# A change to a kernel

A Trainium2 kernel in raw Bass. Each change is traced through the code before it is run; then its result is given, and at the end why.

## The inputs

From the reference program:

~~~python
D_MODEL = 2048
BATCH = 1
SEQ = 256
DEPTH = 1
HEAD_DIM = 128
N_HEADS_DIFF = 6
N_HEADS_MOBA = 4
N_HEADS_DIL = 6
N_SELF_HEADS = N_HEADS_DIFF + N_HEADS_MOBA + N_HEADS_DIL
W_DIFF = N_HEADS_DIFF * HEAD_DIM
W_MOBA = N_HEADS_MOBA * HEAD_DIM
W_DIL = N_HEADS_DIL * HEAD_DIM
MIX_WIDTH = W_DIFF + W_MOBA + W_DIL
DIFF_QK_DIM = HEAD_DIM // 2
Q_BLOCK = 128
MOBA_BLOCK = 256
MOBA_TOPK = 3
MOBA_Q_CHUNK = 64
DIL_PAIRS = ((128, 1), (512, 4), (2048, 16))
DIL_BLOCK = 128
N_BUCKETS = 32
REL_MAX_DIST = 2048
N_MEM = 256
N_MEM_HEADS = 4
MEM_WIDTH = N_MEM_HEADS * HEAD_DIM
D_FF = 5632
CONV_WIDTH = 3
NORM_EPS = 1e-6
NEG_INF = -1e30
MIX_WIDTH_2 = D_MODEL
NSA_HEADS = 8
NSA_KV_HEADS = 2
HEAD_DIM_2 = MIX_WIDTH_2 // 2 // NSA_HEADS
NSA_WIDTH = NSA_HEADS * HEAD_DIM_2
GQA_GROUP = NSA_HEADS // NSA_KV_HEADS
KV_WIDTH = NSA_KV_HEADS * HEAD_DIM_2
ROPE_DIM = HEAD_DIM_2 // 4
ROPE_THETA = 500000.0
CMP_LEN = 32
CMP_STRIDE = 16
CMP_HIDDEN = 2 * HEAD_DIM_2
SEL_LEN = 64
def setup_inputs(seed=0):
    out = dict(first_inputs(seed))
    for name, value in second_inputs(seed + 1).items():
        if name != "x":
            out[name + "_2"] = value
    return out
def setup_inputs(seed=0):
    import zlib
    import numpy as np
    out = dict(_drawn_inputs(seed))
    spreads = {}
    factors = {'g_mix': 2.874,
     'diff_subln': 4.049,
     'g_cross': 8.0,
     'g_mem': 8.0,
     'g_ffn': 3.803,
     'conv_b': 8.0,
     'ff1_pre_g_2': 4.503,
     'ff1_post_g_2': 6.37,
     'mix_pre_g_2': 3.498,
     'mix_post_g_2': 13.6,
     'cmp_pos_k_2': 8.0,
     'nsa_gate_b_2': 50.085,
     'conv_b_2': 3.144,
     'rg_b_a_2': 54.164,
     'rg_b_i_2': 40.398,
     'attn_out_g_2': 27.918,
     'rec_out_g_2': 27.885,
     'ff2_pre_g_2': 22.925,
     'ff2_post_g_2': 37.391,
     'ple_pre_g_2': 34.612,
     'ple_post_g_2': 25.516,
     'cmp_pos_v_2': 6.571}
    for name, (base, spread) in spreads.items():
        noise = np.random.default_rng([zlib.crc32(name.encode()), seed]).standard_normal(out[name].shape)
        drawn = base * np.exp(spread * noise) if base else spread * noise
        out[name] = __import__('jax').numpy.asarray(drawn.astype(out[name].dtype))
    for name, factor in factors.items():
        out[name] = (out[name] * factor).astype(out[name].dtype)
    return out
~~~

## The kernel

This version passes the check below. Parts that the changes do not touch are left out, as marked.

~~~python
import math
from contextlib import ExitStack
import numpy as np
import concourse.bass as bass
from concourse import mybir
F32 = mybir.dt.float32
F32R = mybir.dt.float32r
I32 = mybir.dt.int32
ALU = mybir.AluOpType
ACT = mybir.ActivationFunctionType
AX_X = mybir.AxisListType.X
P = 128
# ... lines 13 to 16 left out
FC = FF // P
# ... lines 18 to 38 left out
PHASES = [("w_in", 5, 8), ("w_in_b", 7, 8), ("w_out", 4, 8), ("w_ckv", 2, 8), ("w_cq", 1, 8), ("w_co", 4, 2),
          ("up", 22, 8), ("down", 4, 22), ("ff1_up", 22, 8), ("ff1_down", 4, 22),
          ("in_c", 1, 8), ("nsa", 9, 0), ("wo_a", 4, 4), ("wo_r", 4, 4),
          ("ff2_up", 22, 8), ("ff2_down", 4, 22), ("ple_gate", 4, 8), ("ple_proj", 4, 1)]
PH = {}
_u = _c = 0
for _name, _cbs, _upc in PHASES:
    PH[_name] = dict(name=_name, u0=_u, c0=_c, cbs=_cbs, upc=_upc)
# ... lines 47 to 144 left out
def program(nc, a, out):
    with ExitStack() as ctx:
# ... lines 147 to 165 left out
        HR = sb("HR", "h", [P, FC, 2, T], F32R)
# ... lines 167 to 171 left out
        S = sb("S", "s", [P, 2688])
# ... lines 173 to 177 left out
        acc = ctx.enter_context(nc.psum_tensor("acc", [P, 8, 512], F32))
# ... lines 179 to 183 left out
        t1_full, acc_free = sem("t1_full"), sem("acc_free")
# ... lines 185 to 227 left out
        def bank_of(g):
            return 4 * ((g + 1) % 2) if g < PH["in_c"]["c0"] else 4 * (g % 2)
        def t1_count(g):
            return g + 1 - (0 if g < 5 else 11 if g < 76 else 28)
        def stat_bank(ph):
            return (bank_of(ph["c0"]) + 4) % 8 + 3
# ... lines 234 to 242 left out
        NORMS = ["mix", "mem", "cross", "ffn", "final", "ff1_pre", "ff1_post", "mix_pre",
                 "attn", "rec", "mix_post", "ff2_pre", "ff2_post", "ple_pre", "ple_post"]
# ... lines 245 to 249 left out
        SRC = {n: 4 * i for i, n in enumerate(["ffn", "final", "ff1_pre", "mix_pre", "ff2_pre",
# ... lines 251 to 270 left out
        maps_of = [[m for m, (pp, _) in enumerate(maps) if pp == p] for p in range(16)]
# ... lines 272 to 305 left out
        T1R = sb("T1R", "t1", [P, 4, T], F32R)
        T2R = sb("T2R", "t2", [P, 4, T], F32R)
        XCH = [(T1R if c < 4 else T2R)[:, c % 4, :] for c in range(8)]
        XCL = [HR[:, c // 2, c % 2, :] for c in XC_LO]
        XC = HFc[:, OF + 8:OF + 16, :]
        LA = HFc[:, ZX:ZX + 8, :]
        IX = HF[:, CBR + 1616:CBR + 3664].rearrange("p (c t) -> p c t", t=T)
        A_ = OPF[:, 0:2048].rearrange("p (c t) -> p c t", t=T)
        SPC = [8, 16, 24, 32, 48]
        NSUM = [16, 40]
        block = ctx.enter_context(nc.Block())
        @block.sync
        def _(sp):
            def load_x(g):
                sp.dma_start(X[:, 4 * g:4 * g + 4, :], a["x"].rearrange("(c p) t -> p c t", p=P)[:, 4 * g:4 * g + 4, :])\
                  .then_inc(x_in[g], 16)
            def load(u, more, src):
                if u >= SLOTS:
                    sp.wait_ge(lo_done, more + (u - SLOTS + 1))
                s = u % SLOTS
                w = src.shape[-1]
                sp.dma_start(raw[:, s, :].rearrange("p (k n) -> p k n", n=w), src).then_inc(raw_full[s], 16)
            def stream(name, col, weight, rows=256, width=NB):
                ph = PH[name]
                def block(c, i):
                    for u in range(ph["upc"]):
                        w, first = weight(c), col(c, i)
                        if name == "w_in" and c == 0 and u < 4:
                            load_x(u)
                        src = w[u * rows:(u + 1) * rows, bass.ds(first, width)]
                        load(ph["u0"] + c * ph["upc"] + u, i * (2 * ph["upc"]),
                             src.rearrange("(k p) n -> p k n", p=P))
                run_blocks(sp, ph, block, peel=1 if name == "w_in" else 0)
            def plain(w, first=0):
                return (lambda c, i: i * (2 * NB) + (c * NB + first)), (lambda c: w)
            def pairs(g, u, first_u=0):
                return ((lambda c, i: i * NB + ((c // 2) * NB + (first_u if c % 2 else 0))),
                        (lambda c: u if c % 2 else g))
            stream("w_in", *plain(a["w_in"]))
            for s in range(56):
                cb, r = LATE_COLS[s // 8], s % 8
                load(PH["w_in_b"]["u0"] + s, 0,
                     a["w_in"][256 * r:256 * r + 256, NB * cb:NB * cb + NB].rearrange("(k p) n -> p k n", p=P))
            for s, (c, r) in enumerate(OUT_UNITS):
                load(PH["w_out"]["u0"] + s, 0,
                     a["w_out"][256 * r:256 * r + 256, NB * c:NB * c + NB].rearrange("(k p) n -> p k n", p=P))
            stream("w_ckv", *plain(a["w_ckv"]))
            stream("w_cq", *plain(a["w_cq"]))
            stream("w_co", *plain(a["w_co"]))
            stream("up", *pairs(a["w_up"], a["w_up"], FF))
            stream("down", *plain(a["w_down"]))
            stream("ff1_up", *pairs(a["ff1_w_gate_2"], a["ff1_w_up_2"]))
            stream("ff1_down", *plain(a["ff1_w_down_2"]))
            stream("in_c", *plain(a["w_in_2"], 1024))
            for s, unit in enumerate(STAGE):
                if unit[0] == "w":
                    _, _, col, u = unit
                    src = a["w_in_2"][256 * u:256 * u + 256, col:col + NB].rearrange("(k p) n -> p k n", p=P)
                elif unit[0] == "c":
                    src = a[("cmp_k_w1_2", "cmp_v_w1_2")[unit[1]]][512 * unit[2]:512 * unit[2] + 512, :]\
                        .rearrange("(l p) n -> p l n", p=P)
                elif unit[0] == "g":
                    src = a["w_in_2"][1024 * unit[1]:1024 * unit[1] + 1024, 2560:2560 + P].rearrange("(k p) n -> p k n", p=P)
                else:
                    src = a[("rg_w_a_2", "rg_w_i_2")[unit[1]]].rearrange("h i j -> i h j")
                load(PH["nsa"]["u0"] + s, 0, src)
            for name, row in (("wo_a", 0), ("wo_r", 1024)):
                for n in range(16):
                    c, u = n // 4, n % 4
                    load(PH[name]["u0"] + n, 0,
                         a["w_out_2"][row + 256 * u:row + 256 * u + 256, NB * c:NB * c + NB]
                         .rearrange("(k p) n -> p k n", p=P))
            stream("ff2_up", *pairs(a["ff2_w_gate_2"], a["ff2_w_up_2"]))
            stream("ff2_down", *plain(a["ff2_w_down_2"]))
            stream("ple_gate", *plain(a["w_ple_gate_2"]))
            stream("ple_proj", *plain(a["w_ple_proj_2"]))
            for g in range(4):
                sp.wait_ge(out_done, g + 1)
                sp.dma_start(out.rearrange("(c p) t -> p c t", p=P)[:, 4 * g:4 * g + 4, :],
                             X[:, 4 * g:4 * g + 4, :]).then_inc(out_stored, 16)
            sp.wait_ge(out_stored, 16 * 4)
        @block.tensor
        def _(pe):
            def stat(name, src, bank=7):
                pe.wait_ge(colsum_ready, N[name] + 1)
                pe.wait_ge(ones_set, 1)
# ... lines 392 to 397 stand in the diff
                chunks = 1024 // width
                def block(c, i):
                    g = ph["c0"] + c
                    if g == 1:
                        pe.wait_ge(rt_sb, 1)
                    if g >= 2:
                        pe.wait_ge(acc_free, i * 2 + (g - 1))
                    b = bank_of(g)
                    for u in range(ph["upc"]):
                        n = ph["u0"] + c * ph["upc"] + u
                        s = n % SLOTS
                        ready(u)
                        pe.wait_ge(lo_done, i * (2 * ph["upc"]) + (n + 1))
                        for k in range(chunks):
                            x = opr(chunks * u + k)
                            last = u == ph["upc"] - 1 and k == chunks - 1
                            first = u == 0 and k == 0
                            for t in range(tiles):
                                col = k * width + t * P
                                if t % 2 == 0 or first:
                                    pe.matmul(acc[:, b + t, :], wh[:, s, col:col + P], x,
                                              start=first, stop=False)
                                mm = pe.matmul(acc[:, b + t, 0:T], wl[:, s, col:col + P], x[:, 0, :],
                                               start=False, stop=last and t % 2 == 0)
                                if t % 2 == 1 and not first:
                                    mm = pe.matmul(acc[:, b + t, :], wh[:, s, col:col + P], x,
                                                   start=False, stop=last)
                        mm.then_inc(units_used, 1)
                    if norm and isinstance(i, int) and c == 0:
                        stat(norm, colsum, bank=stat_bank(ph))
                    if after:
                        after(c)
                run_blocks(pe, ph, block, peel=2 if after else 1 if norm else 0)
            def from_op(first, per_unit=2):
                return (lambda k: OPR[:, k, :, :]), (lambda u: pe.wait_ge(xs_lo, first + per_unit * (u + 1)))
            pe.wait_ge(tab_loaded, 48)
            pe.matmul(acc[0:16, 2, :], HF[0:32, 0:16], HF[0:32, 512:1024], start=True, stop=True).then_inc(rt_ps, 1)
            gemm("w_in", *from_op(XS["mix"]), norm="mix")
            pe.wait_ge(cst_loaded, 16)
            def unit(n, g, ks, first, last):
                s = n % SLOTS
                pe.wait_ge(lo_done, n + 1)
                for k in range(2):
                    for t in range(4):
                        col = k * NB + t * P
                        dst, w_hi, w_lo = shared_tile(g, t), wh[:, s, col:col + P], wl[:, s, col:col + P]
                        pe.matmul(dst, w_hi, ks[k][:, 0, :], start=first and k == 0 and t % 2 == 0, stop=False,
                                  skip_group_check=True)
                        pe.matmul(dst, w_hi, ks[k][:, 1, :], start=False, stop=False, skip_group_check=True)
                        mm = pe.matmul(dst, w_lo, ks[k][:, 0, :], start=False, stop=last and k == 1,
                                       skip_group_check=True)
                mm.then_inc(units_used, 1)
            def scores(p):
                h = HEADS[p]
                pe.wait_ge(a_q, p + 1)
                if p == 6:
                    pe.wait_ge(d_var, 3)
                for m in maps_of[p]:
                    if m >= 2:
                        pe.wait_ge(a_sb, m if p >= 6 else m - 1)
                    lo, hi = (64 * maps[m][1], 64 * maps[m][1] + 64) if h < 6 else (0, P)
                    q, k, b = Qrev[p % 2], HFc[:, KC[h], :], score_bank(m)
                    pe.matmul(acc[:, b, 0:256], q[lo:hi, 0:P], k[lo:hi, :], start=True, stop=True)
                    pe.matmul(acc[:, b, 256:384], q[lo:hi, P:T], k[lo:hi, 0:P],
                              start=True, stop=True).then_inc(a_s, 1)
                if 1 <= p < 6:
                    pe.wait_ge(a_pt, p)
                if p >= 1:
                    pe.wait_ge(v_nat, p)
                for kt in range(2):
                    mm = pe.transpose(turned_v(p)[:, kt * P:(kt + 1) * P],
                                      HFc[:, VC[h], kt * P:(kt + 1) * P], ident[:, :])
                mm.then_inc(v_tp, 1)
            def turn(p):
                pe.wait_ge(a_pn, p + 1)
                if p >= 1:
                    pe.wait_ge(a_pt, p)
                if p < 6:
                    pe.wait_ge(v_nat, p + 1)
                pe.transpose(acc[:, 6, 0:P], Pn[:, 0:P], ident[:, :])
# ... lines 478 to 489 left out
                          start=False, stop=True).then_inc(a_o, 1)
            def attention(step):
                p = place_of(step, lambda p: LAG[p] + 1)
                if p is not None:
                    values(p)
                p = place_of(step, lambda p: LAG[p])
                if p is not None:
                    turn(p)
                p = place_of(step, lambda p: 0)
                if p is not None:
                    scores(p)
                if step in (28, 31, 34):
                    j = (step - 28) // 3
                    pe.wait_ge(d_sq, j + 1)
                    pe.matmul(acc[:, 4 + j, :], ones[:, :], HF[:, DSQ + 512 * j:DSQ + 512 * (j + 1)],
                              start=True, stop=True).then_inc(d_ps, 1)
            for s in range(56):
                g, u = PH["w_in_b"]["c0"] + s // 8, s % 8
                if u == 0:
                    pe.wait_ge(acc_free, g - 1)
                unit(PH["w_in_b"]["u0"] + s, g, [OPR[:, 2 * u + k, :, :] for k in range(2)], u == 0, u == 7)
                attention(s)
            for s, (c, r) in enumerate(OUT_UNITS):
                g = PH["w_out"]["c0"] + c
                first, last = s in (0, 6, 16, 24), s in (13, 15, 23, 31)
                if first:
                    pe.wait_ge(acc_free, g - 1)
                pe.wait_ge(xs_lo, XS["attn1"] + (13 if r in (3, 4) else 9 if r >= 5 else 3))
                unit(PH["w_out"]["u0"] + s, g, [HR[:, OUT_AT[2 * r + k], :, :] for k in range(2)], first, last)
                attention(56 + s)
                if s == 25:
                    stat("mem", colsum)
            gemm("w_ckv", lambda k: OPR[:, k, :, :], lambda u: pe.wait_ge(xs_lo, XS["mem"] + 16))
            gemm("w_cq", lambda k: HR[:, k, :, :], lambda u: pe.wait_ge(xs_lo, XS["cross"] + 2 * (u + 1)))
            pe.wait_ge(acc_free, PH["w_cq"]["c0"])
            stat("cross", colsum, bank=stat_bank(PH["w_cq"]))
            pe.wait_ge(proj_out, 8)
            for n in range(2):
                for j in range(4):
                    h, kt = (4 * n + j) // 2, j % 2
                    mm = pe.transpose(acc[:, 6 + n, j * P:(j + 1) * P],
                                      HFc[:, MKV + 4 + h, kt * P:(kt + 1) * P], ident[:, :])
                mm.then_inc(m_vtp, 1)
            mv = HF[:, MV:MV + 1024].rearrange("p (h t d) -> p h t d", h=4, t=2)
            Pm = [S[:, 0:512], S[:, 512:1024]]
            PTm = [S[:, 1024:1536], S[:, 1536:2048]]
            def m_scores(h):
                if h >= 2:
                    pe.wait_ge(m_p, h - 1)
                for t in range(2):
                    mm = pe.matmul(acc[:, h % 2, t * T:(t + 1) * T], HFc[:, MQ + h, t * P:(t + 1) * P],
                                   HFc[:, MKV + h, :], start=True, stop=True)
                mm.then_inc(m_s, 1)
            def m_turn(h):
                pe.wait_ge(m_pn, h + 1)
                if h >= 2:
                    pe.wait_ge(m_pt, h - 1)
                for kt in range(2):
                    for t in range(2):
                        mm = pe.transpose(acc[:, 2 + h % 2, kt * T + t * P:kt * T + (t + 1) * P],
                                          Pm[h % 2][:, t * T + kt * P:t * T + (kt + 1) * P], ident[:, :])
                mm.then_inc(m_tp, 1)
            def m_values(h):
                pe.wait_ge(m_pt, h + 1)
                if h >= 2:
                    pe.wait_ge(xs_lo, XS["catt"] + h - 1)
                for kt in range(2):
                    mm = pe.matmul(acc[:, 4 + h % 2, 0:T], mv[:, h, kt, :], PTm[h % 2][:, kt * T:(kt + 1) * T],
                                   start=(kt == 0), stop=(kt == 1))
                mm.then_inc(m_o, 1)
            pe.wait_ge(m_vnat, 2)
            m_scores(0)
            for h in range(4):
                if h + 1 < 4:
                    m_scores(h + 1)
                m_turn(h)
                m_values(h)
            pe.wait_ge(xs_lo, XS["catt"] + 4)
            gemm("w_co", *from_op(XS["catt"]))
            def from_hidden(f):
# ... lines 570 to 579 stand in the diff
            vcn = HF[0:NCMP, NC + 30:NC + 286].rearrange("p (g d) -> p g d", g=2)
            vsw = HF[:, NV:NV + 1024].rearrange("p (b g t d) -> p b g t d", b=2, g=2, t=2)
            swap = HF[0:32, OF * T:OF * T + 32]
            def gate_unit(n, g, u):
                s = n % SLOTS
                pe.wait_ge(lo_done, n + 1)
                for k in range(8):
                    x, first, last = OPR[:, 8 * u + k, :, :], u == 0 and k == 0, u == 1 and k == 7
                    w_hi, w_lo, dst = wh[:, s, k * P:(k + 1) * P], wl[:, s, k * P:(k + 1) * P], shared_tile(g, 0)
                    pe.matmul(dst, w_hi, x[:, 0, :], start=first, stop=False, skip_group_check=True)
                    pe.matmul(dst, w_hi, x[:, 1, :], start=False, stop=False, skip_group_check=True)
                    mm = pe.matmul(dst, w_lo, x[:, 0, :], start=False, stop=last, skip_group_check=True)
                mm.then_inc(units_used, 1)
            def cmp_unit(n, c, u):
                s = n % SLOTS
                if u == 0:
                    pe.wait_ge(cb_lo, 2 - c)
                pe.wait_ge(lo_done, n + 1)
                for k in range(4):
                    l = 4 * u + k
                    bh = CBRT[:, 2 * c, l * 30:l * 30 + P]
                    bl = CBRT[:, 2 * c + 1, l * 30:l * 30 + P]
                    w_h, w_l = wh[:, s, k * T:(k + 1) * T], wl[:, s, k * T:(k + 1) * T]
                    pe.matmul(acc[:, 4 + c, 0:T], bh, w_h, start=(l == 0), stop=False)
                    pe.matmul(acc[:, 4 + c, 0:T], bl, w_h, start=False, stop=False)
                    mm = pe.matmul(acc[:, 4 + c, 0:T], bh, w_l, start=False, stop=(l == 31))
                mm.then_inc(units_used, 1)
            def gate_pairs(n, r):
                s = n % SLOTS
                pe.wait_ge(xc_lo, 8)
                pe.wait_ge(lo_done, n + 1)
                for j in range(4):
                    q = 4 * r + j
                    if q == 0:
                        pe.wait_ge(acc_free, g0 + 8)
                        pe.wait_ge(rope_rd, 7)
                    if q >= 3:
                        pe.wait_ge(r_sig, q - 2)
                    for t in range(2):
                        h = 2 * j + t
                        dst = acc[:, RG_BANKS[q], t * T:(t + 1) * T]
                        w_hi, w_lo = wh[:, s, h * P:(h + 1) * P], wl[:, s, h * P:(h + 1) * P]
                        pe.matmul(dst, w_hi, XCH[h], start=(t == 0), stop=False, skip_group_check=True)
                        pe.matmul(dst, w_hi, XCL[h], start=False, stop=False, skip_group_check=True)
                        mm = pe.matmul(dst, w_lo, XCH[h], start=False, stop=True, skip_group_check=True)
                    if j < 3:
                        mm.then_inc(r_ps, 1)
                mm.then_inc(units_used, 1)
            def n_scores(h):
                g = h // 4
                if h == 0:
                    pe.wait_ge(c_kv, 1)
                    pe.wait_ge(v_nat, 18)
                pe.wait_ge(rope_done, 5 if h < 4 else 6 if h < 6 else 7)
                if h >= 1:
                    pe.wait_ge(n_pt, h)
                q = HFc[:, h, :]
                for br, kc in ((0, 12 + g), (1, 16 + g)):
                    pe.matmul(acc[:, 4 + br, 0:P], q[:, 0:P], HFc[:, kc, 0:P], start=True, stop=True)
                    pe.matmul(acc[:, 4 + br, P:3 * P], q[:, P:T], HFc[:, kc, :], start=True, stop=True)
                for t in range(2):
                    mm = pe.matmul(acc[:, 4, 384 + NCMP * t:384 + NCMP * (t + 1)], q[:, t * P:(t + 1) * P],
                                   kTc[:, NCMP * g:NCMP * (g + 1)], start=True, stop=True)
                mm.then_inc(n_s, 1)
            def n_turn(h):
                pn = nsa_p[h % 2]
                pe.wait_ge(n_pn, h + 1)
                for br in range(2):
                    o = 416 * br
                    pe.transpose(acc[:, 4 + br, 0:P], pn[:, o:o + P], ident[:, :])
                    pe.transpose(acc[:, 4 + br, P:2 * P], pn[:, o + P:o + 2 * P], ident[:, :])
                    pe.transpose(acc[:, 4 + br, 2 * P:3 * P], pn[:, o + 2 * P:o + 3 * P], ident[:, :])
                for t in range(2):
                    mm = pe.transpose(acc[0:NCMP, 4 + t, 3 * P:4 * P],
                                      pn[:, 384 + NCMP * t:384 + NCMP * (t + 1)], ident[:, :])
                mm.then_inc(n_tp, 1)
            ptt = HF[:, NPT:NPT + 768].rearrange("p (b n) -> p b n", b=2)
            ptc = HF[0:NCMP, NPT + 768:NPT + 1024]
            def n_values(h):
                g = h // 4
# ... lines 660 to 669 left out
            def rope(step):
                if step in TURNS_OF_ROPE:
# ... lines 672 to 675 left out
                    else:
                        pe.wait_ge(acc_free, g0 + (0, 1, 1, 2, 3, 4, 4)[j])
# ... lines 678 to 688 left out
            def turn_values(b):
                if b == 0:
                    pe.wait_ge(rope_rd, 4)
                else:
                    pe.wait_ge(v_nat, 17)
                    pe.wait_ge(acc_free, g0 + 3)
                for j in range(4):
                    g, kt = j // 2, j % 2
                    mm = pe.transpose(acc[:, 7, j * P:(j + 1) * P],
                                      HFc[:, 14 + 4 * b + g, kt * P:(kt + 1) * P], ident[:, :])
                mm.then_inc(v_tp, 1)
            def compressed(step):
                if step == 47:
                    pe.wait_ge(v_nat, 18)
                    pe.wait_ge(c_gelu, 2)
                    for c in range(2):
                        for j in range(2):
                            mm = pe.transpose(acc[:, 7, (2 * c + j) * 30:(2 * c + j + 1) * 30],
                                              CHID[c][:, j * P:(j + 1) * P], ident[0:30, 0:30])
                    mm.then_inc(c_tp, 1)
                if step == 48:
                    pe.wait_ge(c_tps, 1)
                    pe.wait_ge(w2_loaded, 32)
                    for j in range(2):
                        pe.matmul(acc[:, 7, 0:30], W2[0][:, j * P:(j + 1) * P], CHIDT[:, 0, j, :],
                                  start=(j == 0), stop=(j == 1))
                    for g in range(2):
                        for j in range(2):
                            mm = pe.matmul(acc[0:NCMP, 7, P + g * P:P + (g + 1) * P],
                                           CHIDT[:, 1, j, NCMP * g:NCMP * (g + 1)],
                                           W2[1][:, j * P:(j + 1) * P], start=(j == 0), stop=(j == 1))
                    mm.then_inc(c_out, 1)
            for s, item in enumerate(STAGE):
                n = n0 + s
                if item[0] == "w":
                    _, e, _, u = item
                    first, last = u == (4 if e == 8 else 0), u == (3 if e == 8 else 7)
                    if first:
                        pe.wait_ge(acc_free, g0 + e - 1)
                    unit(n, g0 + e, [OPR[:, 2 * u + k, :, :] for k in range(2)], first, last)
                elif item[0] == "c":
                    cmp_unit(n, item[1], item[2])
                elif item[0] == "g":
                    if item[1] == 0:
                        pe.wait_ge(acc_free, g0 + 3)
                    gate_unit(n, g0 + 4, item[1])
                else:
                    gate_pairs(n, item[1])
                rope(s)
                if s in (25, 38):
                    turn_values((25, 38).index(s))
                compressed(s)
                if s == 50:
                    pe.wait_ge(c_kv, 1)
                    pe.wait_ge(gt_sig, 1)
                    for t in range(2):
                        mm = pe.transpose(acc[:, 7, 24 * t:24 * t + 24], HFc[0:24, ZG, t * P:(t + 1) * P],
                                          ident[0:24, 0:24])
                    mm.then_inc(gt_tp, 1)
                if s - 4 in NSTART:
                    n_values(NSTART.index(s - 4))
                if s - 3 in NSTART:
                    n_turn(NSTART.index(s - 3))
                if s in NSTART:
                    n_scores(NSTART.index(s))
            for n in range(16):
                c, u = n // 4, n % 4
                if u == 0:
                    pe.wait_ge(acc_free, PH["wo_a"]["c0"] + c - 1)
                pe.wait_ge(xs_lo, XS["nsa"] + 2 * u + 2)
                unit(PH["wo_a"]["u0"] + n, PH["wo_a"]["c0"] + c, [OPR[:, 8 + 2 * u + k, :, :] for k in range(2)],
                     u == 0, u == 3)
                if n == 1:
                    stat("attn", colsum)
            for n in range(16):
                c, u = n // 4, n % 4
                if u == 0:
                    pe.wait_ge(acc_free, PH["wo_r"]["c0"] + c - 1)
                pe.wait_ge(xs_lo, XS["nsa"] + 8 + 2 * u + 2)
                unit(PH["wo_r"]["u0"] + n, PH["wo_r"]["c0"] + c, [OPR[:, 2 * u + k, :, :] for k in range(2)],
# ... lines 769 to 778 stand in the diff
        @block.scalar
        def _(act):
            act.dma_start(vec[:, :], a["vec"]).then_inc(vec_loaded, 16)
            act.dma_start(SM[0:24, 56:57], a["gate_b"]).then_inc(gb_loaded, 16)
            act.dma_start(ident[:, :], a["cst"][:, 0:P]).then_inc(cst_loaded, 16)
            act.dma_start(HF[0:32, 0:16], a["table"]).then_inc(tab_loaded, 16)
            act.dma_start(HF[0:32, 512:1024], a["onehot"]).then_inc(tab_loaded, 16)
            act.dma_start(HF[0:16, 1024:1536], a["diag"]).then_inc(tab_loaded, 16)
            act.dma_start(T2[:, 0, :], a["lam"].rearrange("a n -> (a n)").partition_broadcast(P))\
               .then_inc(lam_loaded, 16)
            def split(u, i, upc=0):
                s = u % SLOTS
                act.wait_ge(raw_full[s], i * (2 * upc * 16 // SLOTS) + 16 * (u // SLOTS + 1))
                if u >= SLOTS:
                    act.wait_ge(units_used, i * (2 * upc) + (u - SLOTS + 1))
                act.activation(wh[:, s, :], raw[:, s, :], ACT.Copy).then_inc(hi_done, 1)
            def splits(ph, c, i, first=0, end=None):
                for u in range(first, end or ph["upc"]):
                    n = ph["u0"] + c * ph["upc"] + u + LEAD
                    if n < UNITS:
                        split(n, i, ph["upc"])
            def take(ph, c, i, tiles=4, used=None):
                g = ph["c0"] + c
                if used is None:
                    act.wait_ge(units_used, i * (2 * ph["upc"]) + (ph["u0"] + (c + 1) * ph["upc"]))
                else:
                    act.wait_ge(units_used, used)
                if g >= 1:
                    act.wait_ge(acc_free, i * 2 + g)
                b = bank_of(g)
                act.activation(T1[:, 0:tiles, :], acc[:, b:b + tiles, T:2 * T], ACT.Copy).then_inc(t1_full, 1)
            def gemm(name, after=lambda c, i: None, tiles=4, norm=None):
                ph = PH[name]
                def block(c, i):
                    if norm and isinstance(i, int) and c == 0:
                        std(norm)
                    else:
                        splits(ph, c, i)
                    take(ph, c, i, tiles)
                    after(c, i)
                run_blocks(act, ph, block, peel=1 if norm else 0)
            def std(name, dst=RSTD, factor=1.0):
                act.wait_ge(inv_ready, N[name] + 1)
                act.activation(dst[:, :], S[:, 2304:2304 + T], ACT.Sqrt, scale=factor * factor)\
                   .then_inc(rstd_ready, 1)
            def prep(src, gain, dst, norm=None, ph=None, sq=None):
                for c in range(DC):
                    if ph and c >= 6 and c % 2 == 0:
                        split(ph["u0"] + LEAD + c // 2 - 3, 0)
                    if norm == "cross" and c % 4 == 0:
                        act.wait_ge(acc_free, PH["w_out"]["c0"] + c // 4 + 1)
                    elif norm and c % 4 == 0:
                        act.wait_ge(ssq_src, SRC[norm] + c // 4 + 1)
                    act.activation(dst(c), src(c), ACT.Copy, scale=v(gain, c)).then_inc(xs_hi, 1)
                if ph:
                    for u in range(DC // 2 - 3, ph["upc"]):
                        split(ph["u0"] + LEAD + u, 0)
                        if sq:
                            square(sq, u - (DC // 2 - 3))
                    if sq:
                        square(sq, 3)
            def square(name, g):
                if g == 3:
                    act.wait_ge(sq_added, 3 * PRE[name] + 2)
                act.activation(SQ_AT[g], X[:, 4 * g:4 * g + 4, :].rearrange("p c t -> p (c t)"), ACT.Square)\
                   .then_inc(sq_done, 1)
            act.wait_ge(vec_loaded, 16)
            for u in range(DC // 2):
                if u % 2 == 0:
                    act.wait_ge(x_in[u // 2], 16)
                for c in (2 * u, 2 * u + 1):
                    act.activation(OPR[:, c, 0, :], X[:, c, :], ACT.Copy, scale=v("g_mix", c)).then_inc(xs_hi, 1)
                split(u, 0)
            act.wait_ge(rt_sb, 1)
            act.dma_start(rtab_dram.ap(), HF[0:16, 1536:2048]).then_inc(rt_out, 16)
            for u in range(DC // 2, DC // 2 + LEAD):
                split(u, 0)
                square("mix", u - DC // 2)
            act.wait_ge(lam_sum, 1)
            act.activation(SM[:, LAMS + 2:LAMS + 4], SM[:, LAMS:LAMS + 2], ACT.Exp).then_inc(lam_exp, 1)
# ... lines 859 to 866 left out
            def q_rev(p):
# ... lines 868 to 870 left out
                elif p == 6:
                    act.wait_ge(acc_free, PH["w_in_b"]["c0"] + 5)
                elif p == 12:
                    act.wait_ge(acc_free, PH["w_in_b"]["c0"] + 7)
# ... lines 875 to 893 left out
            def o_hi(p):
# ... lines 895 to 899 left out
                else:
                    act.activation(HR[:, OUT_AT[h], 0, :], src, ACT.Copy).then_inc(xs_hi, 1)
            def attention(step):
# ... lines 903 to 917 left out
                for j in range(3):
# ... lines 919 to 922 left out
                    if step == 32 + 3 * j:
                        act.wait_ge(d_mix, j + 1)
                        act.activation(HR[:, 2 * j:2 * j + 2, 0, :], sq.rearrange("p (c t) -> p c t", t=T), ACT.Copy)\
# ... lines 926 to 944 left out
            prep(lambda c: X[:, c, :], "g_cross", lambda c: HR[:, c, 0, :], "cross", PH["w_ckv"], "cross")
# ... lines 946 to 971 left out
            def ff_up(name, f, conv, norm):
                ph = PH[name]
                def pair(j, i):
# ... lines 975 to 997 left out
                    act.activation(HR[:, bass.ds(i * 4 + 4 * j, 4), 0, :], T2[:, :, :], ACT.Copy).then_inc(hid_hi, 1)
# ... lines 999 to 1003 left out
            std("final")
            prep(lambda c: X[:, c, :], "ff1_pre_g_2", lambda c: OPR[:, c, 0, :], "ff1_pre", PH["ff1_up"], "ff1_pre")
            ff_up("ff1_up", 1, False, "ff1_pre")
            gemm("ff1_down")
            std("ff1_post", factor=0.5)
            prep(lambda c: X[:, c, :], "mix_pre_g_2", lambda c: OPR[:, c, 0, :], "mix_pre", PH["in_c"], "mix_pre")
# ... lines 1010 to 1012 left out
            gemm("in_c", norm="mix_pre")
            n0, g0 = PH["nsa"]["u0"], PH["nsa"]["c0"]
# ... lines 1015 to 1051 left out
            for s in range(84):
# ... lines 1053 to 1075 left out
                if s == 49:
                    act.wait_ge(gb_loaded, 16)
                    act.wait_ge(acc_free, g0 + 5)
# ... lines 1079 to 1086 left out
                if s in CONV0:
                    act.wait_ge(acc_free, g0 + (6 if s < 60 else 7))
# ... lines 1089 to 1134 left out
            std("mix_post")
            prep(lambda c: X[:, c, :], "ff2_pre_g_2", lambda c: OPR[:, c, 0, :], "ff2_pre", PH["ff2_up"], "ff2_pre")
            ff_up("ff2_up", 2, False, "ff2_pre")
            gemm("ff2_down")
            std("ff2_post", factor=0.5)
            prep(lambda c: X[:, c, :], "ple_pre_g_2", lambda c: OPR[:, c, 0, :], "ple_pre", PH["ple_gate"], "ple_pre")
# ... lines 1141 to 1143 left out
            act.activation(HR[:, 8:10, 0, :], HF[:, 12288:12800].rearrange("p (c t) -> p c t", t=T),
# ... lines 1145 to 1149 left out
            gemm("ple_gate", gate_after, norm="ple_pre")
# ... lines 1151 to 1153 left out
        def _(dve):
# ... lines 1155 to 1167 left out
            def collect(ph, c, i, dst, tiles=4):
                g = ph["c0"] + c
                dve.wait_ge(t1_full, i * 2 + t1_count(g))
                b = bank_of(g)
                dve.tensor_tensor(dst, acc[:, b:b + tiles, 0:T], T1[:, 0:tiles, :], ALU.add).then_inc(acc_free, 1)
            def collected(ph, c, i):
                dve.wait_ge(acc_free, i * 2 + (ph["c0"] + c + 1))
            def gemm(name, evac, norm=None):
                ph = PH[name]
                def block(c, i):
                    if norm and isinstance(i, int) and c == 0:
                        fold(norm)
                        rstd(norm, bank=stat_bank(ph))
# ... lines 1181 to 1216 left out
            def rstd(name, width=D, bank=7, wait=True):
# ... lines 1218 to 1220 left out
                dve.tensor_scalar(var, acc[:, bank, 0:T], 1.0 / width, EPS, ALU.mult, ALU.add).then_inc(var_ready, 1)
# ... lines 1222 to 1326 left out
            def o_lo(p):
                if p >= 6:
                    at = OUT_AT[HEADS[p]]
                    dve.wait_ge(xs_hi, XS["attn1"] + 3 + p - 5)
                    dve.tensor_tensor(HR[:, at, 1, :], acc[:, 7, 0:T][:, ::-1],
                                      HR[:, at, 0, :].bitcast(F32), ALU.subtract).then_inc(xs_lo, 1)
            def sub_norm(step):
                for j in range(3):
# ... lines 1335 to 1347 left out
                    if step == 33 + 3 * j:
                        dve.wait_ge(xs_hi, XS["attn1"] + j + 1)
                        dve.tensor_tensor(HR[:, 2 * j:2 * j + 2, 1, :], sq.rearrange("p (c t) -> p c t", t=T),
                                          HR[:, 2 * j:2 * j + 2, 0, :].bitcast(F32), ALU.subtract).then_inc(xs_lo, 1)
            def evac_in(e):
                g, cb = PH["w_in_b"]["c0"] + e, LATE_COLS[e]
                dve.wait_ge(units_used, PH["w_in_b"]["u0"] + 8 * e + 8)
                dve.tensor_tensor(HFc[:, 4 * cb:4 * cb + 4, :], shared_tiles(g), bc(RSTD[:, :], 4), ALU.mult)\
                   .then_inc(acc_free, 1)
            def evac_out(c, s):
                dve.wait_ge(units_used, PH["w_out"]["u0"] + s + 1)
                x = X[:, 4 * c:4 * c + 4, :]
                dve.tensor_tensor(x, shared_tiles(PH["w_out"]["c0"] + c), x, ALU.add).then_inc(acc_free, 1)
# ... lines 1361 to 1390 left out
            prep(XS["cross"], lambda c: X[:, c, :], "g_cross", HR, PH["w_ckv"], sq="cross")
# ... lines 1392 to 1397 left out
            rstd("cross", bank=stat_bank(PH["w_cq"]))
# ... lines 1399 to 1426 left out
            def ff_up(name, f, conv, norm):
                ph = PH[name]
                def pair(j, i):
                    n = 11 * f + j + 1
                    if j == 0:
                        fold(norm)
                        rstd(norm, bank=stat_bank(ph))
# ... lines 1434 to 1459 left out
                    dve.tensor_tensor(HR[:, bass.ds(i * 4 + 4 * j, 4), 1, :], T2[:, :, :],
                                      HR[:, bass.ds(i * 4 + 4 * j, 4), 0, :].bitcast(F32), ALU.subtract)\
# ... lines 1462 to 1469 left out
            gemm("down", residual("final"))
            dve.wait_ge(ssq_src, SRC["final"] + 4)
            fold("final", X[:, 12:16, :])
            rstd("final")
# ... lines 1474 to 1481 left out
            prep_x(XS["ff1"], "ff1_pre_g_2", PH["ff1_up"], "ff1_pre", final_scale)
            ff_up("ff1_up", 1, False, "ff1_pre")
            gemm("ff1_down", to_y(Y, 0))
            dve.wait_ge(acc_free, PH["in_c"]["c0"])
            fold("ff1_post", Y[:, 12:16, :])
            rstd("ff1_post")
            prep_x(XS["mixp"], "mix_pre_g_2", PH["in_c"], "mix_pre",
                   post_norm(Y, 0, "ff1_post_g_2", ssq_src, SRC["mix_pre"]))
            gemm("in_c", scaled(8, RSTD, 8), norm="mix_pre")
            n0, g0 = PH["nsa"]["u0"], PH["nsa"]["c0"]
# ... lines 1492 to 1530 left out
            def rotate(j, chunk, bank):
# ... lines 1532 to 1536 left out
                dve.tensor_tensor(part, acc[0:32, bank, :].rearrange("p (c t) -> p c t", t=T),
# ... lines 1538 to 1599 left out
            def evac_stage(e, step):
# ... lines 1601 to 1603 left out
                dve.tensor_tensor(HFc[:, c:c + n, :], src, bc(RSTD[:, :], n), ALU.mult).then_inc(acc_free, 1)
# ... lines 1605 to 1691 left out
            for n in range(16):
                if n % 4 == 3:
# ... lines 1694 to 1696 left out
                    dve.tensor_tensor(HFc[:, 4 * c:4 * c + 4, :], shared_tiles(ph["c0"] + c), bc(RSTD[:, :], 4),
                                      ALU.mult).then_inc(acc_free, 1)
# ... lines 1699 to 1715 left out
            for n in range(16):
                if n % 4 == 3:
# ... lines 1718 to 1720 left out
                    dve.tensor_tensor(T2[:, :, :], shared_tiles(ph["c0"] + c), bc(RSTDM[:, :], 4), ALU.mult)\
                       .then_inc(acc_free, 1)
                    dve.wait_ge(acc_free, ph["c0"] + c + 1)
# ... lines 1724 to 1731 left out
            dve.wait_ge(acc_free, PH["ff2_up"]["c0"])
            fold("mix_post", HFc[:, 12:16, :])
            rstd("mix_post")
            prep_x(XS["ff2"], "ff2_pre_g_2", PH["ff2_up"], "ff2_pre",
                   post_norm(HFc, 0, "mix_post_g_2", ssq_src, SRC["ff2_pre"]))
            ff_up("ff2_up", 2, False, "ff2_pre")
            gemm("ff2_down", to_y(Y, 0))
            dve.wait_ge(acc_free, PH["ple_gate"]["c0"])
            fold("ff2_post", Y[:, 12:16, :])
            rstd("ff2_post")
            prep_x(XS["ple"], "ple_pre_g_2", PH["ple_gate"], "ple_pre",
                   post_norm(Y, 0, "ff2_post_g_2", ssq_src, SRC["ple_pre"]))
            dve.wait_ge(xs_hi, XS["p"] + 1)
            dve.tensor_tensor(HR[:, 8:10, 1, :], HF[:, 12288:12800].rearrange("p (c t) -> p c t", t=T),
                              HR[:, 8:10, 0, :].bitcast(F32), ALU.subtract).then_inc(xs_lo, 1)
            gemm("ple_gate", scaled(0, RSTD, 0, done=pg_pre), norm="ple_pre")
# ... lines 1748 to 1762 left out
        def _(gp):
# ... lines 1764 to 1786 left out
            squares("final", four(X, n=3), ssq_src, SRC["final"] + 1)
            squares("ff1_post", four(Y, n=3), acc_free, PH["ff1_down"]["c0"] + 1)
            squares("attn", four(HFc, OF, 1), n_of, 8, 0)
            squares("rec", four(HFc, OF + 8, 1), r_h, 1, 0)
            squares("mix_post", four(HFc, n=3), wo_done, 1)
            squares("ff2_post", four(Y, n=3), acc_free, PH["ff2_down"]["c0"] + 1)
# ... lines 1793 to 1797 left out
def kernel(**inputs):
# ... lines 1799 to 1811 left out
    arrays["vec"] = _np.ascontiguousarray(_np.concatenate(
        [_np.asarray(inputs[name]).reshape(-1, P) for name, _ in VECS], axis=0).T)
# ... lines 1814 to 1820 left out
~~~

## The check

Each version is built for the chip and then run in the instruction-level simulator with its race detector on. The run must end, and the outputs must be finite and agree with the reference within bounds. A version can fail by a data race, a semaphore race, a deadlock, NaN or inf, wrong values, a read of memory that it has not written, or a refusal by the build. The simulator fills memory that was never written with NaN and refuses most reads of bytes that still belong to an earlier tile.

## Change 1, to the kernel above

~~~diff
--- before.py
+++ after.py
@@ -392,6 +392,13 @@
                 pe.matmul(acc[:, bank, 0:T], ones[:, :], src, start=True, stop=True).then_inc(stat_ready, 1)
                 pe.wait_ge(var_ready, N[name] + 1)
             colsum = S[:, 1024:1280]
+            def keep_busy(n, x):
+                for _ in range(n):
+                    pe.matmul(acc[:, 4, :], x[:, 0, 0:P], x, start=True, stop=True)
+            def seam(name, x):
+                keep_busy(20, x)
+                stat(name, colsum)
+                keep_busy(28, x)
             def gemm(name, opr, ready, tiles=4, norm=None, after=None):
                 ph = PH[name]
                 width = 1024 // (8 if tiles == 1 else 2)
@@ -570,10 +577,10 @@
                 return (lambda k: HR[:, k, :, :]), (lambda u: pe.wait_ge(hid_lo, 11 * f + u // 2 + 1))
             gemm("up", *from_op(XS["ffn"]), norm="ffn")
             gemm("down", *from_hidden(0))
-            stat("final", colsum)
+            seam("final", HR[:, 0, :, :])
             gemm("ff1_up", *from_op(XS["ff1"]), norm="ff1_pre")
             gemm("ff1_down", *from_hidden(1))
-            stat("ff1_post", colsum)
+            seam("ff1_post", HR[:, 0, :, :])
             gemm("in_c", *from_op(XS["mixp"]), norm="mix_pre")
             n0, g0 = PH["nsa"]["u0"], PH["nsa"]["c0"]
             kTc = HF[:, NC:NC + 30]
@@ -769,10 +776,10 @@
                      u == 0, u == 3)
                 if n == 1:
                     stat("rec", colsum)
-            stat("mix_post", colsum)
+            seam("mix_post", T1R[:, 0:2, :])
             gemm("ff2_up", *from_op(XS["ff2"]), norm="ff2_pre")
             gemm("ff2_down", *from_hidden(2))
-            stat("ff2_post", colsum)
+            seam("ff2_post", HR[:, 0, :, :])
             gemm("ple_gate", *from_op(XS["ple"]), norm="ple_pre")
             gemm("ple_proj", lambda k: HR[:, 8 + k, :, :], lambda u: pe.wait_ge(xs_lo, XS["p"] + 1))
             stat("ple_post", colsum)
~~~

### Trace

1. The hunks in order.
- Hunk 1 adds `keep_busy(n, x)`: n PE matmuls into `acc[:, 4, :]` (whole bank 4), each `start=True, stop=True`, with stationary `x[:, 0, 0:P]` and moving `x`. It carries no wait and no increment. It also adds `seam`: 20 such matmuls, `stat(name, colsum)`, then 28 more.
- Hunk 2 calls `seam("final", HR[:, 0, :, :])` after `down`, and `seam("ff1_post", HR[:, 0, :, :])` after `ff1_down`.
- Hunk 3 calls `seam("mix_post", T1R[:, 0:2, :])` after the `wo_r` loop, and `seam("ff2_post", HR[:, 0, :, :])` after `ff2_down`.

2. Operand legality. `HR` is `[P, FC, 2, T]` F32R, so `HR[:, 0, :, :]` is `[128, 2, 256]`: 512 moving columns. `x[:, 0, 0:P]` is 128 by 128. The output is 512 fp32 in one bank. `opr(...)` already hands PE this moving shape (`x = opr(chunks * u + k)`), and the Trainium skill's PSUM page allows one matmul output of at most one bank. `T1R[:, 0:2, :]` has the same shape, F32R. A stationary operand in F32R is still an SBUF operand of equal type to the moving one. Nothing here is refused on the printed lines.

3. Who wrote `x`? For `final`, `gemm("down", *from_hidden(0))` reads `HR[:, k, :, :]` after `hid_lo`, with k = 0 in its first unit, so both halves of chunk 0 exist and PE has already waited for them. The same holds for `ff1_post` and `ff2_post`. For `mix_post`, `XCH` for c = 0, 1 is `T1R[:, 0:2, :]`, read by `gate_pairs` after `xc_lo >= 8`. The bytes are written. Whether something rewrites the tile of `T1R` near the end of `wo_r` lies in left-out lines.

4. Which groups surround the first seam? Summing `cbs`: w_in starts at 0, w_in_b 5, w_out 12, w_ckv 16, w_cq 18, w_co 19, up 23, down 45, ff1_up 49, ff1_down 71, in_c 75, nsa 76, wo_a 85, wo_r 89, ff2_up 93, ff2_down 115, ple_gate 119. The constants in `t1_count` agree: 11 groups (7 + 4) bypass T1 before 76, and 28 (11 + 9 + 4 + 4) do afterwards.
- `down` is g = 45..48. `bank_of(45) = 4 * (46 % 2) = 0`, `bank_of(46) = 4`, `bank_of(47) = 0`, `bank_of(48) = 4 * (49 % 2) = 4`.
- The last group of `down`, g = 48, therefore fills banks 4, 5, 6, 7.

5. Is bank 4 drained before the first `keep_busy` matmul? Last block of `down`: PE waits `acc_free >= 47` (`i * 2 + (g - 1)`), which covers groups 0..46. It then accumulates 22 units into banks 4..7, and the last `mm.then_inc(units_used, 1)` is what lets ACT start.
- ACT in `take`: `act.wait_ge(units_used, ...)`, `act.wait_ge(acc_free, i * 2 + g)`, then it reads `acc[:, b:b + tiles, T:2 * T]`, which is banks 4..7, columns 256..511.
- DVE in `collect`: `dve.wait_ge(t1_full, ...)`, then it reads `acc[:, b:b + tiles, 0:T]` of the same banks and increments `acc_free` to 49.
- PE's next instruction after the final unit is the first of the 20 matmuls into `acc[:, 4, :]`, with no wait of its own. `down` is called with neither `norm` nor `after`, so nothing stands between them in `gemm`.
The question is whether any earlier PE wait implies `acc_free >= 49`. It cannot: those waits precede the very increment that releases ACT for group 48.

6. Does the wait in `stat` help? `pe.wait_ge(colsum_ready, N[name] + 1)` sits inside `stat`, after the 20 matmuls. It does order `stat`'s own write of bank 7: the column sum of "final" folds `X[:, 12:16, :]`, which follows the last residual. That explains why the old `stat("final", colsum)` was sound on bank 7, and it covers the 28 later matmuls too. The leading 20 are uncovered.

7. Effect at that seam. PE matmuls start in program order, so the first extra one follows the last real one directly, while ACT's read has just been released and DVE's comes after ACT's. `start=True` overwrites all 512 columns of bank 4 on every partition. ACT's `T:2T` read and DVE's `0:T` read thus have an unordered PE write on the same bytes. The Trainium skill's PSUM page says TensorE writing while ScalarE or VectorE reads the same bank and quadrant raises `PSUM_COLLISION` and that nothing arbitrates. The values would be damaged as well: tile 0 of group 48 becomes a product of `HR` chunk 0 with itself.

8. Second seam, `ff1_post`. ff1_down is g = 71..74, and `bank_of(74) = 4 * (75 % 2) = 4`. Same pattern: the 20 matmuls overwrite bank 4 of group 74 before `take` and `collect` have read it.

9. Third seam, `mix_post`. g = 92 is the last group; `bank_of(92) = 4 * (92 % 2) = 0`, and `bank_of(91) = 4`. PE's last wait in the loop is `acc_free >= 89 + 3 - 1 = 91`, covering groups 0..90. DVE's evacuation of group 91 through `shared_tiles` is not among them, so if its tiles include bank 4, that `acc_free` wait does not order that read. The definition of `shared_tile` is left out, so this one stays conditional.

10. Fourth seam, `ff2_post`. ff2_down is g = 115..118, with `bank_of(118) = 0` and `bank_of(117) = 4 * (117 % 2) = 4`. PE waited `acc_free >= 117`, covering groups 0..116. Group 117's reads of bank 4 have no wait before the 20 matmuls. A whole block of g = 118 lies between, so timing usually hides it, but no semaphore orders it.

11. The trailing 28 matmuls. After `var_ready`, the next groups are 49 (bank 0), 75 (`bank_of(75) = 4 * (75 % 2) = 4`, PE's own later `start=True`), 93 (bank 4) and 119 (bank 4). PE overwrites its own scratch in order, and `acc_free` for the earlier groups is already implied by the column sum. `stat_bank(in_c) = (4 + 4) % 8 + 3 = 3`, clear of bank 4. These close.

12. Weighing. The first fault met is the leading `keep_busy(20, x)` at the "final" seam. It writes bank 4 while group 48 there awaits ACT's and DVE's reads, on every schedule, since those reads are released only by the matmul just before it. Nothing can deadlock, because no semaphore count changes. Wrong values would follow too, but the race detector should report the unordered PSUM access first. The forecast is a data race on PSUM bank 4.

Verdict before the run: it fails with a data race (chance of passing: 3 in 100).

### Result

The version failed with a data race.

~~~text
PsumBankConflict: PSUM bank conflict (core 0): Activation READ(acc) and the earlier PE WRITE(acc) both use PSUM bank 4, partitions 0-31, and nothing orders them: the earlier instruction is PE instruction #7711 and engine Activation is only synchronized with PE instructions through #7692.
Prior Instruction I-7673 :  PE Matmult out=[dt.float32@acc_set+2048:[[4096, 128], [1, 512]]] in=[dt.float32r@HR_55_set:[[22528, 128], [1, 512]], dt.float32r@HR_55_set:[[22528, 128], [1, 128]]] start_tensor_calc=True stop_tensor_calc=True tile_size=(128, 128) tile_position=(0, 0) 
Current Instruction I-16148 : ACT Activation wait:S[acc_free]>=R[Activation_tmp_16145] out=[dt.float32@T1_58_set:[[1024, 128], [1, 1024]]] in=[dt.float32@acc_set+2304:[[4096, 128], [512, 4], [1, 256]], 0, 1, 0] func=ActivationFunctionType.Copy  update:S[t1_full]++1
~~~

## Trying a fix

Steps 5 to 8 found it: PE #7711 writes `acc_set+2048` (bank 4) from `HR_55_set`, unordered with Activation's `acc_set+2304` read, synchronized only through #7692. Every `seam` must wait until `acc_free` reaches the next phase's `c0`, which also mends steps 9 and 10.

~~~diff
--- before.py
+++ after.py
@@ -396,5 +396,6 @@
                 for _ in range(n):
                     pe.matmul(acc[:, 4, :], x[:, 0, 0:P], x, start=True, stop=True)
-            def seam(name, x):
+            def seam(name, x, after):
+                pe.wait_ge(acc_free, PH[after]["c0"])
                 keep_busy(20, x)
                 stat(name, colsum)
@@ -578,8 +579,8 @@
             gemm("up", *from_op(XS["ffn"]), norm="ffn")
             gemm("down", *from_hidden(0))
-            seam("final", HR[:, 0, :, :])
+            seam("final", HR[:, 0, :, :], "ff1_up")
             gemm("ff1_up", *from_op(XS["ff1"]), norm="ff1_pre")
             gemm("ff1_down", *from_hidden(1))
-            seam("ff1_post", HR[:, 0, :, :])
+            seam("ff1_post", HR[:, 0, :, :], "in_c")
             gemm("in_c", *from_op(XS["mixp"]), norm="mix_pre")
             n0, g0 = PH["nsa"]["u0"], PH["nsa"]["c0"]
@@ -777,8 +778,8 @@
                 if n == 1:
                     stat("rec", colsum)
-            seam("mix_post", T1R[:, 0:2, :])
+            seam("mix_post", T1R[:, 0:2, :], "ff2_up")
             gemm("ff2_up", *from_op(XS["ff2"]), norm="ff2_pre")
             gemm("ff2_down", *from_hidden(2))
-            seam("ff2_post", HR[:, 0, :, :])
+            seam("ff2_post", HR[:, 0, :, :], "ple_gate")
             gemm("ple_gate", *from_op(XS["ple"]), norm="ple_pre")
             gemm("ple_proj", lambda k: HR[:, 8 + k, :, :], lambda u: pe.wait_ge(xs_lo, XS["p"] + 1))
~~~

The waits are for 49, 75, 93 and 119. DVE's increment follows its own read and, through `t1_full`, ACT's, so bank 4 is drained. No deadlock is expected: those increments need no later PE work. The chief risk is hidden behind the first fault: `T1R[:, 0:2, :]` may be rewritten by left-out DVE or ACT lines around `mix_post`, and `HR` chunk 0 may likewise be touched. That keeps the chance moderate. Chance of passing: 72 in 100.

The patched version passed the check.

The run confirms that the added waits clear the reported conflict and end without deadlock; it was not run on a chip. "Every `seam` must wait" is too strong: at "ff2_post", a wait for `acc_free` 118 would already cover bank 4's last user, group 117. The forecast's "through `t1_full`, ACT's" does not fit "mix_post", where DVE alone reads group 92 on the printed lines. That no other engine rewrites `T1R[:, 0:2, :]` or `HR` chunk 0 unordered with the fillers' reads rests on the passing run, since lines that could write them are left out. Given up is the overlap of the leading 20 matmuls with the last group's evacuation.

## Why change 1 failed

The deciding rule is the Trainium skill's PSUM page: accesses by two engines to one bank and quadrant must be ordered, and the hardware does not arbitrate. Before the change, PE's next write after each of these phases came after `stat`'s wait on `colsum_ready`. A chip would be harmed too: a collision if they overlap, and overwritten sums for any read that comes late (not run).

The trace in hindsight. The forecast was right. Steps 5 to 7 decided it. Step 9's "PE's last wait in the loop is `acc_free >= 91`" is false: `xs_lo` and `lo_done` waits follow it; 91 is only the last `acc_free` wait. Step 10's "no semaphore orders it" is not established: group 118's `lo_done` waits may imply group 117's reads, depending on `LEAD` and DVE lines left out. Step 8's "before `take` and `collect` have read it" and step 12's "on every schedule" are too strong: the reads and the fillers are unordered, so a late enough filler could come after the reads. Step 9's hazard depends on the unseen `shared_tile` and, as in step 10, on what the `lo_done` waits imply. The result settles step 2: the build accepted the `HR` operands. Step 8's second fault is absent from the patched version, which waits for `acc_free` 75 there. For steps 9 and 10 it waits for 93 and 119 before using bank 4, covering groups 91 and 117 and also the last groups, 92 and 118.

To carry over. When filler matmuls are added at a phase boundary of a kernel with alternating PSUM banks, compute which banks the last groups fill, and check that a wait before the first filler covers every reader of the bank it writes.
